# A change to a kernel

A Trainium2 kernel in Tile. Each change is traced through the code before it is run; then its result is given, and at the end why.

## The inputs

From the reference program:

~~~python
D_MODEL = 1024
BATCH = 1
SEQ = 256
DEPTH = 1
N_META = 16
BLOCK = 128
LEAD_PAD = BLOCK - N_META
SB_HEAD_DIM = 64
SB_WIDTH = D_MODEL // 2
SB_HEADS = SB_WIDTH // SB_HEAD_DIM
HG_HEAD_DIM = 128
HG_WIDTH = D_MODEL - SB_WIDTH
HG_HEADS = HG_WIDTH // HG_HEAD_DIM
MIX_WIDTH = SB_WIDTH + HG_WIDTH
IN_SPLITS = [SB_WIDTH, SB_WIDTH, SB_WIDTH, HG_WIDTH, HG_WIDTH, HG_WIDTH, HG_WIDTH]
IN_PROJ_WIDTH = sum(IN_SPLITS)
N_GROUPS = 4
EXPERTS_PER_GROUP = 8
N_EXPERTS = N_GROUPS * EXPERTS_PER_GROUP
TOP_K_IN_GROUP = 2
EXPERT_FF = D_MODEL // 2
MOE_BLOCK = 128
EPS = 1e-6
DEPTH_2 = 2
N_MEM = 256
HEAD_DIM = 64
MAIN_W = 3 * D_MODEL // 4
N_HEADS = MAIN_W // HEAD_DIM
MEM_HEADS = 4
MEM_W = D_MODEL - MAIN_W
MEM_HEAD_DIM = MEM_W // MEM_HEADS
MIX_W = MAIN_W + MEM_W
NSA_KV_HEADS = 1
NSA_KV_W = NSA_KV_HEADS * HEAD_DIM
CMP_LEN = 32
CMP_STRIDE = 16
CMP_HIDDEN = 4 * HEAD_DIM
SLC_BLOCK = 64
SLC_TOPK = 16
WINDOW = 512
NSA_Q_CHUNK = 64
FORCE_SCORE = 1.0e4
MOBA_BLOCK = 256
def setup_inputs(seed=0):
    out = dict(first_inputs(seed))
    for name, value in second_inputs(seed + 1).items():
        if name != "x":
            out[name + "_2"] = value
    return out
def setup_inputs(seed=0):
    import zlib
    import numpy as np
    out = dict(_drawn_inputs(seed))
    spreads = {}
    factors = {'hg_gain': 3.282,
     'g_ffn': 2.777,
     'b_router_group': 7.214,
     'b_router_expert': 6.059,
     'g_final': 2.701,
     'a_cmp_pe_k_2': 8.0,
     'a_cmp_w1_k_2': 3.085,
     'a_cmp_w2_k_2': 3.262,
     'a_cmp_pe_v_2': 6.098,
     'a_w_mem_kv_2': 2.828,
     'b_w_mem_kv_2': 2.88,
     'ffn_conv_b_2': 8.0}
    for name, (base, spread) in spreads.items():
        noise = np.random.default_rng([zlib.crc32(name.encode()), seed]).standard_normal(out[name].shape)
        drawn = base * np.exp(spread * noise) if base else spread * noise
        out[name] = jnp.asarray(drawn.astype(out[name].dtype))
    for name, factor in factors.items():
        out[name] = (out[name] * factor).astype(out[name].dtype)
    return out
~~~

## The kernel

This version passes the check below. Parts that the changes do not touch are left out, as marked.

~~~python
from contextlib import ExitStack
import numpy as np
import concourse.bass as bass
import concourse.tile as tile
from concourse import mybir
F32 = mybir.dt.float32
F32R = mybir.dt.float32r
I32 = mybir.dt.int32
U32 = mybir.dt.uint32
AF = mybir.ActivationFunctionType
ALU = mybir.AluOpType
AX = mybir.AxisListType
# ... lines 13 to 19 stand in the diff
def shape_consts():
    p = np.arange(128)[:, None] % 64
# ... lines 22 to 30 left out
    K = Ctx()
    nc = K.nc = tc.nc
    K.tc, K.I, K.out, K.tap = tc, I, out, tap
    def mm(o, a, b, start, stop):
        return nc.tensor.matmul(o, a, b, start=start, stop=stop, skip_group_check=True)
    def bank():
        return K.psp.tile([128, 512], F32, name="ps", tag="ps")
    def wtile():
        return K.ring.tile([128, 4096], F32, name="wt", tag="wt")
    def rpow(dst, src, scale, eps, on=nc.gpsimd):
        n = dst.shape[-1]
        on.tensor_scalar(out=dst, in0=src, scalar1=scale, scalar2=eps, op0=ALU.mult, op1=ALU.add)
        return nc.gpsimd.tensor_tensor(out=dst, in0=dst, in1=K.mhalf[:, 0:n], op=ALU.pow).ins
    def split(src, dims, dst=None, on=nc.vector):
        wh, wl = dst or (K.wsp.tile([128, 1024], F32R, name=n, tag=n) for n in ("wh", "wl"))
        n = 1
        for d in dims:
            n *= d
        wh, wl = [t[:, 0:n].rearrange("p (a b) -> p a b", a=dims[0]) for t in (wh, wl)]
        with ExitStack() as es:
            if K.nbehind:
                K.nbehind -= 1
                for i in K.behind:
                    es.enter_context(tc.issue_after(i))
            nc.scalar.copy(wh, src)
            on.tensor_tensor(out=wl, in0=src, in1=wh.bitcast(F32), op=ALU.subtract)
        return wh, wl
    def pulse(n, ps=None):
        ps = ps or bank()
        for _ in range(n):
            mm(ps[:, 384:512], K.ident, K.ident, True, True)
    K.nbehind = 0
    K.pulse = pulse
    K.mm, K.bank, K.wtile, K.rpow, K.split = mm, bank, wtile, rpow, split
    return K
def mixer(K):
    nc, tc, I, tap, mm, bank, rpow, split = K.nc, K.tc, K.I, K.tap, K.mm, K.bank, K.rpow, K.split
    ident, epsr, h = K.ident, K.epsr, K.h
    V = nc.vector
# ... lines 70 to 72 left out
    a1 = p2.enter_context(tc.tile_pool(name="a1", bufs=1))
    early = ExitStack()
    e1 = early.enter_context(tc.tile_pool(name="e1", bufs=1))
    meta = e1.tile([16, D], F32, name="meta")
    xin = I["x"][0].rearrange("(t p) d -> p t d", p=128)
    nc.sync.dma_start(h[:, 0], xin[:, 0])
    nc.scalar.dma_start(meta, I["meta_tokens"])
    nc.scalar.dma_start(h[:, 1], xin[:, 1])
    nc.scalar.preload_act_table_set("sigmoid_and_others")
# ... lines 82 to 90 stand in the diff
    quarters = [w_in[:, :, 512 * s + 128 * c:512 * s + 128 * c + 128] if s not in (2, 5) else
                w_in[:, 2 * c:2 * c + 2, 512 * s:512 * s + 512] for s in (4, 3, 6, 0, 1, 2, 5) for c in range(4)]
    quarters += [w_out[:, k:k + 1] for k in W_OUT]
    qtile = K.wtile()
    views, loads = [], []
    def refill():
        n = len(views)
        if n < len(quarters):
            q = quarters[n]
# ... lines 100 to 117 stand in the diff
                            fill=0.0, base=0, channel_multiplier=1)
    negone = a1.tile([128, 128], F32, name="negone")
    V.memset(negone, -1.0)
    bd64 = a1.tile([128, 128], F32, name="bd64")
# ... lines 122 to 128 left out
    metri = a1.tile([128, 128], F32, name="metri")
    V.memset(metri, 0.0)
    am = a1.tile([128, 8, 32], F32, name="am")
    V.memset(am, 0.0)
# ... lines 133 to 144 stand in the diff
    def parts():
        pend.append(next(stream))
        return pend.pop(0)
    an = e1.tile([128, 2, D], F32, name="an")
    mq = e1.tile([16, D], F32, name="mq")
    ssq, rstd = ([a1.tile([128, 1], F32, name=f"{n}{t}") for t in range(3)] for n in ("ssq", "rstd"))
    V.memset(ssq[2], 1.0)
    gmix = a1.tile([128, 8], F32, name="gmix")
    par = a1.tile([128, 24], F32, name="par")
    sbg = par[:, 8:12]
# ... lines 155 to 190 stand in the diff
                                       in1=ah[:, k].bitcast(F32), op0=ALU.mult, op1=ALU.subtract)
    begun = ExitStack()
    for i in (a, b):
        begun.enter_context(tc.issue_after(i.ins))
    with tc.issue_after(K.late):
        for j in range(4):
            nc.gpsimd.affine_select(out=metri[32 * j:32 * j + 32, 32 * j:32 * j + 32],
                                    in_=negone[32 * j:32 * j + 32, 0:32], pattern=[[-1, 32]],
                                    compare_op=ALU.is_ge, fill=0.0, base=0, channel_multiplier=1)
            nc.gpsimd.affine_select(out=metri[32 * j:32 * j + 32, 32 * j:32 * j + 32],
                                    in_=metri[32 * j:32 * j + 32, 32 * j:32 * j + 32], pattern=[[0, 32]],
# ... lines 202 to 231 stand in the diff
            po = bank()
            for k in range(8):
                mm(po[:, 0:n], wh[:, k], ah[:, k, c0:], k == 0, False)
# ... lines 235 to 240 stand in the diff
        V.memset(dstm, 0.0)
        po = [bank() for _ in range(2)]
        pm = bank()
        for kp in range(4):
            (wh, wl), wt = parts()
            for kk in range(2):
                k = 2 * kp + kk
                for t in range(2):
                    ts = slice(16 + 128 * t, 144 + 128 * t)
# ... lines 250 to 269 left out
    def evac_f(c, po):
        s1 = a3.tile([128, 272], F32, name="s1", tag="kq", bufs=2)
        nc.scalar.activation(lf[:, c], po, AF.Sigmoid)
        nc.scalar.activation(s1, po, AF.Sigmoid, scale=-1.0)
        V.tensor_scalar(out=hkm[:, c], in0=s1[:, 0:16], scalar1=omlb[:, c:c + 1], scalar2=None, op0=ALU.mult)
        V.tensor_scalar(out=hk[:, c], in0=s1[:, 16:272], scalar1=omlb[:, c:c + 1], scalar2=None, op0=ALU.mult)
    last = []
    def evac_silu(dst):
        def f(c, po):
# ... lines 279 to 290 stand in the diff
    behind.enter_context(tc.issue_after(getattr(tab, "ins", tab)))
    hv = a4.tile([128, 2, 512], F32, name="hv", tag="hv")
    hvm = a4.tile([128, 4, 128], F32, name="hvm")
    kmA = a3.tile([128, 4, 32], F32, name="kmA")
    kmB = a3.tile([128, 4, 32], F32, name="kmB")
# ... lines 296 to 299 left out
    def hg_scan():
        for c in range(4):
            nc.scalar.activation(lf[:, c], lf[:, c], AF.Ln, scale=omlb[:, c:c + 1], bias=lb[:, c:c + 1])
            for (dst, o, n) in ((bcm[:, c], 0, 16), (bc[:, c, 0:128], 16, 128), (bc[:, c, 128:256], 144, 128)):
                V.tensor_tensor_scan(out=dst, data0=ones[:, 0:n], data1=lf[:, c, o:o + n], initial=0.0,
                                     op0=ALU.mult, op1=ALU.add)
    def hg_inter():
# ... lines 307 to 313 stand in the diff
        nc.scalar.activation(dec.unsqueeze(2), bc[:, :, 127:128], AF.Exp)
        V.tensor_tensor(out=kmB[:, :, 0:16], in0=kmA[:, :, 0:16], in1=dec.unsqueeze(2).to_broadcast([128, 4, 16]),
                        op=ALU.mult)
        qi = st["qi"] = a3.tile([128, 4, 256], F32, name="qi", tag="kq", bufs=2)
        nc.scalar.activation(qi, bc, AF.Exp)
        V.tensor_tensor(out=qi, in0=qi, in1=hq, op=ALU.mult)
        kx = st["kx"] = a2.tile([128, 4, 128], F32, name="kx", tag="spe")
        V.tensor_tensor(out=kx, in0=bc[:, :, 127:128].to_broadcast([128, 4, 128]), in1=bc[:, :, 0:128], op=ALU.subtract)
        nc.scalar.activation(kx, kx, AF.Exp)
        V.tensor_tensor(out=kx, in0=kx, in1=hk[:, :, 0:128], op=ALU.mult)
# ... lines 324 to 400 left out
        V.scalar_tensor_tensor(out=s[:, 0:n], in0=z, scalar=0.0, in1=e, op0=ALU.max, op1=ALU.add)
# ... lines 402 to 404 left out
        nc.gpsimd.affine_select(out=v, in_=v, pattern=[[0, 2], [1, 128]], compare_op=ALU.is_gt,
                                fill=0.0, base=0, channel_multiplier=-1)
# ... lines 407 to 452 left out
                w = a2.tile([128, 512], F32, name="wA", tag="wA")
# ... lines 454 to 456 left out
                w = a2.tile([128, 512], F32, name="wB", tag="wB")
# ... lines 458 to 463 left out
    def sb_pv(qd):
        def f():
            wA, wB = st["w", qd]
            qs = US[qd]
            ob = bank()
            for i in range(2):
# ... lines 470 to 474 left out
                for u in range(2):
                    hd = 2 * c + u
                    mm(o_[u][:, 128:256], sv[:, 1, 64 * hd:64 * hd + 64], wB[u][:, 128 * i:128 * i + 128], False, False)
                for u in range(2):
                    mm(o_[u], svm[qs, c, 64 * u:64 * u + 64], wB[u][qs, ci], False, True)
# ... lines 480 to 492 stand in the diff
             [lev_mm(5), sb_z(1), lambda: sb_pv(0)()()], [lev_prep(6)],
             [lev_mm(6), lev_mm(7), hg_done, sb_corr(1)], [sb_exp(1), hg_scores]]
    proj_T(16, lambda c, po: nc.scalar.mul(qT[:, c], po, 0.125))
# ... lines 496 to 501 left out
    rest = [hg_pv(0), hg_pv(1)]
    rest.pop(0)()
    rest.append(sb_pv(1)())
# ... lines 505 to 535 stand in the diff
    K.wsp1.close()
def norm_mix(nc, bank, mm, pool, ob, avg, epsr, gains, gate, mixh, mixl, c0):
    sq = pool.tile([128, 512], F32, name="sq", tag="spe")
    nc.scalar.activation(sq, ob, AF.Square)
    def rest():
        ms = bank()
        mm(ms, avg, sq, True, True)
        rs = pool.tile([128, 512], F32, name="rs", tag="sps", bufs=4)
        nc.scalar.activation(rs, ms, AF.Ln, bias=epsr)
        nc.scalar.activation(rs, rs, AF.Exp, scale=-0.5)
        for i in range(2):
            s = slice(256 * i, 256 * i + 256)
            nc.vector.scalar_tensor_tensor(out=rs[:, s], in0=ob[:, s], scalar=gains[i], in1=rs[:, s], op0=ALU.mult, op1=ALU.mult)
        r3 = rs.rearrange("p (a b) -> p a b", a=2)
        if gate is not None:
            nc.vector.tensor_tensor(out=r3, in0=r3, in1=gate, op=ALU.mult)
        nc.scalar.copy(mixh[:, c0:c0 + 2], r3)
        nc.vector.tensor_tensor(out=mixl[:, c0:c0 + 2], in0=r3, in1=mixh[:, c0:c0 + 2].bitcast(F32), op=ALU.subtract)
# ... lines 554 to 556 left out
BOOST = 5
def expert_stream(K):
    nc, I = K.nc, K.I
    wg_d, wu_d, wd_d = (I[n][0] for n in ("w_expert_gate", "w_expert_up", "w_expert_down"))
# ... lines 561 to 563 left out
    for g in range(8):
        for kk in range(4):
# ... lines 566 to 570 left out
        if g in (1, 3):
            w = I["a_w_mem_kv_2" if g == 1 else "b_w_mem_kv_2"]
            seq.append(w[0].rearrange("(k p) f -> p k f", p=128))
    tiles = []
    def fetch(n):
        while len(tiles) < min(n, len(seq)):
# ... lines 577 to 583 stand in the diff
                t = K.spare.tile([128, 4096], F32, name="st", tag="st")
            else:
                t = K.wtile()
            v = t[:, 0:s.shape[1] * s.shape[2]].rearrange("p (a b) -> p a b", a=s.shape[1])
            if i < len(seq) - 1:
                nc.sync.dma_start(v, s)
            else:
                for hs in (slice(0, 512), slice(512, 1024)):
                    K.last_load = nc.sync.dma_start(v[:, :, hs], s[:, :, hs])
            tiles.append(v)
    pos = [0]
    def take():
        fetch(pos[0] + 1)
# ... lines 597 to 602 stand in the diff
    wg_d, wu_d, wd_d = (I[n][0] for n in ("w_expert_gate", "w_expert_up", "w_expert_down"))
    es = ExitStack()
    K.sp = K.ctx.enter_context(tc.tile_pool(name="sp", bufs=1))
# ... lines 606 to 652 stand in the diff
    def sm(name, n, dt=F32, pool=None):
        return (pool or mpre).tile([128, 2, n], dt, name=name)
    gl, el = lg[:, :, 0:4], lg[:, :, 4:36]
    gmax = sm("gmax", 1)
    V.tensor_reduce(out=gmax, in_=gl, axis=AX.X, op=ALU.max)
    ge = sm("ge", 4)
    V.tensor_tensor(out=ge, in0=gl, in1=gmax.to_broadcast([128, 2, 4]), op=ALU.subtract)
    nc.scalar.activation(ge, ge, AF.Exp)
    pg = sm("pg", 1)
    V.tensor_reduce(out=pg, in_=ge, axis=AX.X, op=ALU.add)
    V.reciprocal(pg, pg)
    gi = sm("gi", 4)
    V.tensor_tensor(out=gi, in0=gl, in1=gmax.to_broadcast([128, 2, 4]), op=ALU.is_lt)
    V.scalar_tensor_tensor(out=gi, in0=gi, scalar=100.0, in1=iota[:, 0:4].unsqueeze(1).to_broadcast([128, 2, 4]),
                           op0=ALU.mult, op1=ALU.add)
    gsel = sm("gsel", 1)
    V.tensor_reduce(out=gsel, in_=gi, axis=AX.X, op=ALU.min)
    goh = sm("goh", 4)
    V.tensor_tensor(out=goh, in0=iota[:, 0:4].unsqueeze(1).to_broadcast([128, 2, 4]), in1=gsel.to_broadcast([128, 2, 4]),
                    op=ALU.not_equal)
    em = sm("em", 32)
    for t in range(2):
        V.scalar_tensor_tensor(out=em[:, t].rearrange("p (g e) -> p g e", g=4),
                               in0=goh[:, t].unsqueeze(2).to_broadcast([128, 4, 8]), scalar=-1e30,
                               in1=el[:, t].rearrange("p (g e) -> p g e", g=4), op0=ALU.mult, op1=ALU.add)
# ... lines 678 to 680 left out
        V.max(out=v8[:, t], in_=em[:, t])
        V.max_index(out=i8[:, t], in_max=v8[:, t], in_values=em[:, t])
# ... lines 683 to 686 left out
    V.tensor_tensor(out=e2, in0=v8[:, :, 1:2], in1=v8[:, :, 0:1], op=ALU.subtract)
    nc.scalar.activation(e2, e2, AF.Exp)
    V.tensor_scalar(out=gt[:, :, 0:1], in0=e2, scalar1=1.0, scalar2=None, op0=ALU.add)
    V.reciprocal(gt[:, :, 0:1], gt[:, :, 0:1])
    V.tensor_tensor(out=gt[:, :, 0:1], in0=gt[:, :, 0:1], in1=pg, op=ALU.mult)
    V.tensor_tensor(out=gt[:, :, 1:2], in0=gt[:, :, 0:1], in1=e2, op=ALU.mult)
    oh = sm("oh", 64, pool=mp)
    oh4 = oh.rearrange("p t (j e) -> p t j e", j=2)
    for t in range(2):
        V.tensor_tensor(out=oh4[:, t], in0=iota[:, 0:32].unsqueeze(1).to_broadcast([128, 2, 32]),
                        in1=idx[:, t].unsqueeze(2).to_broadcast([128, 2, 32]), op=ALU.is_equal)
    ohs = sm("ohs", 32)
    V.tensor_tensor(out=ohs, in0=oh4[:, :, 0], in1=oh4[:, :, 1], op=ALU.add)
# ... lines 700 to 709 left out
        V.tensor_tensor(out=rk[:, t].rearrange("p (j e) -> p j e", j=2), in0=oh4[:, t],
                        in1=pr[:, 32 * t:32 * t + 32].unsqueeze(1).to_broadcast([128, 2, 32]), op=ALU.mult)
    rank = sm("rank", 2)
    V.tensor_reduce(out=rank, in_=rk.rearrange("p t (j e) -> p t j e", j=2), axis=AX.X, op=ALU.add)
    nofit = sm("nofit", 2, pool=mp)
    V.tensor_scalar(out=nofit, in0=rank, scalar1=float(CAP), scalar2=4096.0, op0=ALU.is_ge, op1=ALU.mult)
    slot = mp.tile([128, 2, 2], F32, name="slot")
    V.scalar_tensor_tensor(out=slot, in0=idx, scalar=float(CAP), in1=rank, op0=ALU.mult, op1=ALU.add)
    slotted = V.tensor_tensor(out=slot, in0=slot, in1=nofit, op=ALU.add)
    gate = mp.tile([128, 2, 2], F32, name="gate")
    V.tensor_copy(gate, gt)
    tap("slot", slot)
    tap("gate", gate)
# ... lines 723 to 762 stand in the diff
                        for hf in range(2):
                            hs_ = h[:, t, 512 * hf:512 * hf + 512]
                            V.scalar_tensor_tensor(out=hs_, in0=py[t][hf], scalar=gcol, in1=hs_, op0=ALU.mult, op1=ALU.add)
    def gather(b):
        s = slot
        if b:
            s = m2.tile([128, 2, 2], F32, name="sb", tag="sb")
            V.tensor_scalar(out=s, in0=slot, scalar1=-256.0 * b, scalar2=None, op0=ALU.add)
        ohb = m2.tile([128, 2, 256], F32R, name="ohb", tag="ohb")
        gw = m2.tile([128, 2, 256], F32, name="gw", tag="gw")
        tmp = m2.tile([128, 2, 256], F32, name="tmp", tag="tmp")
        for t in range(2):
            V.tensor_scalar(out=tmp[:, t], in0=iota, scalar1=s[:, t, 0:1], scalar2=None, op0=ALU.is_equal)
            picked = V.scalar_tensor_tensor(out=ohb[:, t], in0=iota, scalar=s[:, t, 1:2], in1=tmp[:, t],
# ... lines 777 to 784 stand in the diff
            V.scalar_tensor_tensor(out=gw[:, t], in0=tmp[:, t], scalar=gate[:, t, 0:1], in1=gw[:, t],
# ... lines 786 to 804 left out
        ps = bank()
# ... lines 806 to 813 left out
    V.tensor_reduce(out=cmax, in_=pc[:, 0:32], axis=AX.X, op=ALU.max)
    over = mp.tile([128, 1], I32, name="over")
    V.tensor_scalar(out=over, in0=cmax, scalar1=float(CAP), scalar2=None, op0=ALU.is_gt)
    gov = mp.tile([128, 2, 32], F32, name="gov")
    V.scalar_tensor_tensor(out=nofit, in0=nofit, scalar=1.0 / 4096, in1=gt, op0=ALU.mult, op1=ALU.mult)
    for t in range(2):
        V.tensor_tensor(out=rk[:, t].rearrange("p (j e) -> p j e", j=2), in0=oh4[:, t],
                        in1=nofit[:, t].unsqueeze(2).to_broadcast([128, 2, 32]), op=ALU.mult)
    V.tensor_tensor(out=gov, in0=rk[:, :, 0:32], in1=rk[:, :, 32:64], op=ALU.add)
    cur = None
    for g in range(8):
# ... lines 825 to 829 left out
        for kk in range(4):
            for j in range(2):
                w = take()
                for c in range(2):
                    k = 2 * kk + c
# ... lines 835 to 840 stand in the diff
        if g2 == 1 and g < 7:
            nxt = gather(g // 2 + 1)
        hs = K.m2b.tile([128, 512], F32, name="hs", tag="hs")
        nc.scalar.activation(hs, pgu[0], AF.Silu)
        V.tensor_tensor(out=hs, in0=hs, in1=pgu[1], op=ALU.mult)
# ... lines 846 to 848 left out
        hT = K.m2b.tile([128, 4, 128], F32, name="hT", tag="hT")
# ... lines 850 to 869 left out
        for hf in range(2):
            nc.scalar.copy(ye[:, hf], pd[hf])
        for t in range(2):
            for hf in range(2):
# ... lines 874 to 882 stand in the diff
    def tail(first):
# ... lines 884 to 887 left out
        junk = m2.tile([128, 8, 256], F32, name="fjunk", tag="xe")
# ... lines 889 to 897 left out
        def factor(t):
            f = fr[:, t:t + 1]
            V.scalar_tensor_tensor(out=f, in0=ss[:, t, 1:2], scalar=1.0 / D, in1=ss[:, t, 0:1], op0=ALU.mult, op1=ALU.add)
            K.late = nc.gpsimd.tensor_tensor(out=f, in0=f, in1=K.mhalf[:, 0:1], op=ALU.pow).ins
            V.tensor_scalar(out=dg[:, t, 0:128], in0=ident, scalar1=f, scalar2=None, op0=ALU.mult)
# ... lines 903 to 967 left out
        K.behind = [a.ins, b.ins]
# ... lines 969 to 974 left out
NH = 12
DFF = 2816
NF = 22
LEAD = 5
# ... lines 979 to 986 left out
    oh = np.zeros((33, 384), np.float32)
# ... lines 988 to 997 left out
def early_loads(K, gffT):
    nc, I, rs = K.nc, K.I, K.rs
    K.wr = rs.tile([128, 8, 36], F32, name="wr")
    nc.gpsimd.dma_start(K.wr[:, :, 0:4], I["w_router_group"][0].rearrange("(k p) e -> p k e", p=128))
    nc.gpsimd.dma_start(K.wr[:, :, 4:36], I["w_router_expert"][0].rearrange("(k p) e -> p k e", p=128))
    for k in range(8):
        nc.gpsimd.tensor_scalar(out=K.wr[:, k], in0=K.wr[:, k], scalar1=gffT[:, k:k + 1], scalar2=None, op0=ALU.mult)
    K.br = rs.tile([128, 36], F32, name="br")
    nc.gpsimd.dma_start(K.br[:, 0:4], I["b_router_group"].to_broadcast([128, 4]))
    nc.gpsimd.dma_start(K.br[:, 4:36], I["b_router_expert"].to_broadcast([128, 32]))
    K.gfx = K.con.tile([128, 8], F32, name="gfx")
    nc.gpsimd.dma_start(K.gfx.rearrange("p (k c) -> p k c", c=2), I["g_ffn"][0].rearrange("(k p c) -> p k c", p=128, c=2))
    K.gfT = K.con.tile([128, 8], F32, name="gfT")
    nc.vector.tensor_copy(K.gfT, gffT)
    K.pe = rs.tile([32, 128], F32, name="pe")
    nc.gpsimd.dma_start(K.pe[0:16], I["a_cmp_pe_k_2"][0].rearrange("(j l) d -> j (l d)", l=2))
    nc.gpsimd.dma_start(K.pe[16:32], I["a_cmp_pe_v_2"][0].rearrange("(j l) d -> j (l d)", l=2))
    K.cn = rs.tile([128, 2, 128], F32, name="cn")
    for i in range(2):
        nc.gpsimd.dma_start(K.cn[0:66, i], I["ffn_conv_w_2"][i].rearrange("w (c p) -> (w c) p", p=128))
        nc.gpsimd.dma_start(K.cn[66:88, i], I["ffn_conv_b_2"][i:i + 1].rearrange("o (c p) -> (o c) p", p=128))
# ... lines 1019 to 1025 stand in the diff
    rl = a1.tile([33, NH], F32R, name="rl")
    nc.vector.tensor_copy(rh, rb)
    nc.vector.tensor_tensor(out=rl, in0=rb, in1=rh.bitcast(F32), op=ALU.subtract)
# ... lines 1029 to 1035 stand in the diff
    nc, bank, ident, con = K.nc, K.bank, K.ident, K.con
    K.swap = con.tile([128, 128], F32, name="swap")
    with K.tc.issue_after(K.late):
        nc.gpsimd.tensor_copy(K.swap[:, 0:64], ident[:, 64:128])
# ... lines 1040 to 1104 left out
def second(K, tail):
# ... lines 1106 to 1137 left out
    K.lnp = es.enter_context(tc.tile_pool(name="lnp", bufs=1, side="right"))
    s2 = es.enter_context(tc.tile_pool(name="s2", bufs=2))
# ... lines 1140 to 1227 left out
    def final_norm(po, gb, bb):
        ov = K.out.rearrange("(t p) d -> p t d", p=128)
        for t in range(2):
            st = s2.tile([128, 2, 6], F32, name="bst", tag="bst")
            for hf in range(2):
                s = h[:, t, HF[hf]]
                V.scalar_tensor_tensor(out=s, in0=s, scalar=ALPHA, in1=po[t][hf], op0=ALU.mult, op1=ALU.add)
                V.bn_stats(out=st[:, hf], in_=s)
            mv = s2.tile([128, 2], F32, name="bmv", tag="bmv")
            V.bn_aggr(out=mv, in_=st)
            rs = s2.tile([128, 1], F32, name="brs", tag="brs")
            rpow(rs, mv[:, 1:2], 1.0, LN_EPS, V)
            for hs in HF:
                s = h[:, t, hs]
                V.scalar_tensor_tensor(out=s, in0=s, scalar=mv[:, 0:1], in1=gb[:, hs], op0=ALU.subtract, op1=ALU.mult)
                V.scalar_tensor_tensor(out=s, in0=s, scalar=rs, in1=bb[:, hs], op0=ALU.mult, op1=ALU.add)
                nc.sync.dma_start(ov[:, t, hs], s)
    def natural(po, parts, first, last, t):
        ts = slice(128 * t, 128 * t + 128)
        for hf in range(2):
            for ah, al, wh, wl in parts:
                mm(po[t][hf], ah[:, ts], wh[:, hf], first, False)
                mm(po[t][hf], al[:, ts], wh[:, hf], False, False)
                mm(po[t][hf], ah[:, ts], wl[:, hf], False, last and ah is parts[-1][0])
    tiles = {}
    def chunk(i, f):
# ... lines 1254 to 1259 left out
        wa, wb, wo = tiles[i, q]
# ... lines 1261 to 1268 left out
    def layer(i, before):
        ls = ExitStack()
        at = ls.enter_context(tc.tile_pool(name="at", bufs=1))
# ... lines 1272 to 1668 left out
    def ffn(i, before):
        fs = ExitStack()
        s3 = fs.enter_context(tc.tile_pool(name="s3", bufs=2))
# ... lines 1672 to 1741 left out
def build(tc, I, out, tap=None):
# ... lines 1743 to 1745 left out
    with ctx:
        con = K.con = ctx.enter_context(tc.tile_pool(name="con", bufs=1))
# ... lines 1748 to 1752 left out
        K.ident = con.tile([128, 128], F32, name="ident")
        nc.gpsimd.memset(K.ident, 1.0)
        nc.gpsimd.affine_select(out=K.ident, in_=K.ident, pattern=[[1, 128]], compare_op=ALU.is_equal,
                                fill=0.0, base=0, channel_multiplier=-1)
        K.epsr = con.tile([128, 1], F32, name="epsr")
        nc.vector.memset(K.epsr, EPS)
        K.mhalf = con.tile([128, 4], F32, name="mhalf")
# ... lines 1760 to 1766 stand in the diff
        second(K, moe(K))
_INS = [
    'x', 'meta_tokens', 'lb_logits', 'g_mix', 'w_in', 'sb_gain', 'hg_gain', 'w_out', 'g_ffn', 'w_router_group',
# ... lines 1770 to 1790 left out
~~~

## The check

Each version is built for the chip and then run in the instruction-level simulator with its race detector on. The run must end, and the outputs must be finite and agree with the reference within bounds. A version can fail by a data race, a semaphore race, a deadlock, NaN or inf, wrong values, a read of memory that it has not written, or a refusal by the build. The simulator fills memory that was never written with NaN and refuses most reads of bytes that still belong to an earlier tile. Tile gives a tile its slot at its first write; tiles of one tag take their slots in the order in which the code first writes them, while other ready work may be reordered; a deadlock over slots is found when the kernel is built.

## Change 1, to the kernel above

~~~diff
--- before.py
+++ after.py
@@ -13,7 +13,8 @@
 PSUM = bass.MemoryType.PSUM
 DRAM = bass.MemoryType.DRAM
 D = 1024
-PA, PB = 24, 6
+AHEAD = (18, 21, 23, 25)
+POOLED = (0, 12, 14, 16)
 EPS = 1e-6
 LEVELS = (64, 32, 16, 8, 4, 2, 1)
 W_OUT = (0, 1, 4, 5, 6, 7, 2, 3)
@@ -82,9 +83,7 @@
     expert_stream(K)
     gm = e1.tile([8, 128], F32, name="gm")
     nc.sync.dma_start(gm, I["g_mix"].rearrange("o (c p) -> (o c) p", p=128))
-    prm = e1.tile([24, 128], F32, name="prm")
     rb = a1.tile([33, NH], F32, name="rb")
-    oh = e1.tile([33, 384], F32, name="oh")
     V.memset(rb, 1e30)
     w_in = I["w_in"][0].rearrange("(k p) f -> p k f", p=128)
     w_out = I["w_out"][0].rearrange("(k p) f -> p k f", p=128)
@@ -100,18 +99,8 @@
             v = qtile[:, 1024 * (n % 4):1024 * (n % 4) + 1024].rearrange("p (a b) -> p a b", a=q.shape[1])
             loads.append(nc.sync.dma_start(v, q))
             views.append(v)
-    def small(dst, src):
-        nc.sync.dma_start(dst, src.rearrange("o (c p) -> (o c) p", p=128))
-    refill()
-    refill()
-    small(prm[0:8], I["lb_logits"])
-    refill()
-    small(prm[8:12], I["sb_gain"])
-    small(prm[12:16], I["hg_gain"])
-    small(prm[16:24], I["g_ffn"])
-    refill()
-    nc.sync.dma_start(rb[0:32], I["rel_bias_2"])
-    nc.sync.dma_start(oh, I["c_rel"])
+    for _ in range(4):
+        refill()
     negtri = a1.tile([128, 128], F32, name="negtri")
     nc.gpsimd.memset(negtri, -1.0)
     nc.gpsimd.affine_select(out=negtri, in_=negtri, pattern=[[-1, 128]], compare_op=ALU.is_ge,
@@ -133,12 +122,12 @@
     def weights():
         for n in range(28):
             v = views[n]
-            yield split(v, v.shape[1:], on=nc.gpsimd if n == 0 else V), v
+            yield split(v, v.shape[1:], on=nc.gpsimd if n in POOLED else V), v
             if n < 20:
                 refill()
-            if n in (18, 21, 24):
+            if n in AHEAD:
                 with tc.issue_after(loads[-1].ins):
-                    K.fetch(n // 3 - 5)
+                    K.fetch(AHEAD.index(n) + 1)
         yield None
     stream = weights()
     pend = []
@@ -155,36 +144,33 @@
     hgg = par[:, 12:16]
     ah = a0.tile([128, 8, 272], F32R, name="ah")
     al = a0.tile([128, 8, 272], F32R, name="al")
-    ohr = a1.tile([33, 384], F32R, name="ohr")
     def factor(t):
         return rpow(rstd[t], ssq[t], 1.0 / D, EPS, V)
     def scale(t):
         V.tensor_scalar(out=an[:, t], in0=h[:, t], scalar1=rstd[t], scalar2=None, op0=ALU.mult)
     with tc.manual_schedule():
-        K.pulse(PA)
+        pss = [bank() for _ in range(8)]
+        pp = pss[7][:, 272:280]
+        K.pulse(12, pss[7])
         V.tensor_tensor_reduce(out=mq, in0=meta, in1=meta, scale=1.0, scalar=0.0, op0=ALU.mult, op1=ALU.add,
                                accum_out=ssq[2][0:16])
-        factor(2)
         for t in range(2):
             nc.scalar.activation(an[:, t], h[:, t], AF.Square, accum_out=ssq[t])
         factor(0)
-        V.tensor_scalar(out=meta, in0=meta, scalar1=rstd[2][0:16], scalar2=None, op0=ALU.mult)
-        pp = bank()
-        nc.tensor.transpose(pp[:, 0:8], gm, ident[0:8, 0:8])
-        V.tensor_copy(gmix, pp[:, 0:8])
+        factor(2)
         scale(0)
         K.late = factor(1)
+        nc.tensor.transpose(pp, gm, ident[0:8, 0:8])
+        V.tensor_copy(gmix, pp)
+        V.tensor_scalar(out=meta, in0=meta, scalar1=rstd[2][0:16], scalar2=None, op0=ALU.mult)
         scale(1)
         pend.append(next(stream))
-        pss = [bank() for _ in range(8)]
         for t in range(2):
             for k in range(8):
-                ks = slice(128 * k, 128 * k + 128)
-                if t == 0:
-                    nc.tensor.transpose(pss[k][:, 0:16], meta[:, ks], ident[0:16, 0:16])
-                nc.tensor.transpose(pss[k][:, 16 + 128 * t:144 + 128 * t], an[:, t, ks], ident)
+                nc.tensor.transpose(pss[k][:, 16 + 128 * t:144 + 128 * t], an[:, t, 128 * k:128 * k + 128], ident)
             if t == 0:
-                K.pulse(PB, pss[7])
+                for k in range(8):
+                    nc.tensor.transpose(pss[k][:, 0:16], meta[:, 128 * k:128 * k + 128], ident[0:16, 0:16])
         for k in range(8):
             a = nc.scalar.activation(ah[:, k], pss[k][:, 0:272], AF.Copy, scale=gmix[:, k:k + 1])
             b = V.scalar_tensor_tensor(out=al[:, k], in0=pss[k][:, 0:272], scalar=gmix[:, k:k + 1],
@@ -202,30 +188,43 @@
                                     compare_op=ALU.is_ge, fill=0.0, base=15, channel_multiplier=-1)
     am_ = nc.gpsimd.tensor_tensor(out=am[:, :, 0:16], in0=ah[:, :, 0:16].bitcast(F32), in1=al[:, :, 0:16].bitcast(F32),
                                   op=ALU.add)
-    pp = bank()
-    nc.tensor.transpose(pp[:, 0:24], prm, ident[0:24, 0:24])
-    V.tensor_copy(par, pp[:, 0:24])
-    V.tensor_copy(ohr, oh)
     early.close()
-    with tc.issue_after(getattr(am_, "ins", am_)):
-        early_loads(K, par[:, 16:24])
     mixh, mixl = ah[:, :, 16:272], al[:, :, 16:272]
     a2 = p2.enter_context(tc.tile_pool(name="a2", bufs=2))
+    prm = a2.tile([24, 128], F32, name="prm", tag="wA")
+    oh = a2.tile([33, 384], F32, name="oh", tag="wB")
+    ohr = a2.tile([33, 384], F32R, name="ohr", tag="wA")
+    tb = a2.tile([NH, 384], F32, name="tb", tag="wB")
+    for o, n, src in ((0, 8, "lb_logits"), (8, 4, "sb_gain"), (12, 4, "hg_gain"), (16, 8, "g_ffn")):
+        nc.sync.dma_start(prm[o:o + n], I[src].rearrange("o (c p) -> (o c) p", p=128))
+    nc.sync.dma_start(rb[0:32], I["rel_bias_2"])
+    nc.sync.dma_start(oh, I["c_rel"])
+    K.boost, K.boostp = ExitStack(), []
+    def boost(n):
+        K.boostp += n * [K.boost.enter_context(tc.tile_pool(name=f"boost{len(K.boostp)}", bufs=n, side="right"))]
+    boost(1)
     p3, p4 = ExitStack(), ExitStack()
     a3 = p3.enter_context(tc.tile_pool(name="a3", bufs=1, side="right"))
     a4 = p4.enter_context(tc.tile_pool(name="a4", bufs=1))
     lbx = a1.tile([128, 4], F32, name="lbx")
     lb = a1.tile([128, 4], F32, name="lb")
     omlb = a1.tile([128, 4], F32, name="omlb")
-    V.tensor_tensor(out=lbx, in0=par[:, 0:4], in1=par[:, 4:8], op=ALU.subtract)
-    nc.scalar.activation(lb, lbx, AF.Sigmoid)
-    V.tensor_scalar(out=omlb, in0=lb, scalar1=-1.0, scalar2=1.0, op0=ALU.mult, op1=ALU.add)
-    work = [[] for _ in range(11)] + [[lambda: biases(K, a1, rb, ohr)]]
+    def parameters():
+        pp = bank()
+        nc.tensor.transpose(pp[:, 0:24], prm, ident[0:24, 0:24])
+        V.tensor_copy(par, pp[:, 0:24])
+        V.tensor_tensor(out=lbx, in0=par[:, 0:4], in1=par[:, 4:8], op=ALU.subtract)
+        nc.scalar.activation(lb, lbx, AF.Sigmoid)
+        V.tensor_scalar(out=omlb, in0=lb, scalar1=-1.0, scalar2=1.0, op0=ALU.mult, op1=ALU.add)
+        V.tensor_copy(ohr, oh)
+        with tc.issue_after(getattr(am_, "ins", am_)):
+            early_loads(K, par[:, 16:24])
+    work = [[] for _ in range(11)] + [[lambda: biases(K, a1, rb, ohr, tb)]]
     def fill():
         if work:
             for f in work.pop(0):
                 f()
-    def proj_T(c0, evac):
+    def proj_T(c0, evac, first=None):
         n = 272 - c0
         for c in range(4):
             (wh, wl), _ = parts()
@@ -235,6 +234,8 @@
                 mm(po[:, 0:n], wh[:, k], al[:, k, c0:], False, False)
             for k in range(8):
                 mm(po[:, 0:n], wl[:, k], ah[:, k, c0:], False, k == 7)
+            if first and c == 0:
+                first()
             evac(c, po[:, 0:n])
             fill()
     def proj_N(dst, dstm):
@@ -279,12 +280,11 @@
             last.append(nc.scalar.activation(dst[:, c], po, AF.Sigmoid))
             V.tensor_tensor(out=dst[:, c], in0=dst[:, c], in1=po, op=ALU.mult)
         return f
-    proj_T(0, evac_f)
+    proj_T(0, evac_f, parameters)
     proj_T(16, evac_silu(hq))
     proj_T(16, evac_silu(sg))
     cmk = a3.tile([128, 7, 64], F32, name="cmk")
     nc.sync.dma_start(cmk, I["c_lev"].rearrange("p (l j) -> p l j", l=7))
-    begun.close()
     with tc.issue_after(getattr(last[-1], "ins", last[-1])):
         tab = nc.scalar.preload_act_table_set("natural_log_exp_and_others")
     behind = ExitStack()
@@ -307,7 +307,7 @@
         dec = a3.tile([128, 4], F32, name="dec")
         V.memset(kmA, 0.0)
         V.memset(kmB, 0.0)
-        em = a3.tile([128, 4, 16], F32, name="em")
+        em = a2.tile([128, 4, 16], F32, name="em", tag="wB")
         V.tensor_tensor(out=em, in0=bcm[:, :, 15:16].to_broadcast([128, 4, 16]), in1=bcm, op=ALU.subtract)
         nc.scalar.activation(em, em, AF.Exp)
         V.tensor_tensor(out=kmA[:, :, 0:16], in0=hkm, in1=em, op=ALU.mult)
@@ -480,13 +480,10 @@
             return norm_mix(nc, bank, mm, a2, ob, bd64, epsr, [sbg[:, 2 * qd + i:2 * qd + i + 1] for i in range(2)],
                             None, mixh, mixl, 2 * qd)
         return f
-    def boost(n):
-        K.boostp.append((K.boost.enter_context(tc.tile_pool(name=f"boost{len(K.boostp)}", bufs=n, side="right")), n))
     def hg_done():
         p3.close()
-        K.boost, K.boostp = ExitStack(), []
         boost(1)
-        K.fetch(4)
+        K.fetch(5)
     work += [[hg_scan], [hg_inter], [hg_inter_mm, lev_prep(0)], [lev_mm(0)],
              [lev_prep(1)], [lev_mm(1), lev_prep(2)], [lev_mm(2)], [lev_prep(3)],
              [sb_z(0), lev_mm(3)], [lev_prep(4)], [lev_mm(4), sb_corr(0)], [lev_prep(5), sb_exp(0)],
@@ -505,31 +502,35 @@
     rest.pop(0)()
     p4.close()
     boost(1)
-    K.fetch(5)
+    K.fetch(6)
     rest.pop(0)()
     behind.close()
+    begun.close()
     p2.close()
     prepare_small(K)
     po = [[bank() for _ in range(2)] for _ in range(2)]
     parts = {}
     for n, k in enumerate(W_OUT):
-        parts[k] = split(views[28 + n].rearrange("p a (b c) -> p (a b) c", b=2), (2, 512))
+        dst = [K.mpre.tile([128, 1024], F32R, name=f"wo{x}") for x in "hl"] if n == 7 else None
+        parts[k] = split(views[28 + n].rearrange("p a (b c) -> p (a b) c", b=2), (2, 512), dst)
         refill()
         if n == 3:
-            boost(BOOST - 2)
+            boost(BOOST - 3)
             K.fetch(3 + BOOST)
+            router = router_logits(K)
         for t in (range(2) if n < 6 else () if n == 6 else (0, 1)):
-            for k_ in (W_OUT[6:] if n == 7 else (k,)):
-                wh, wl = parts[k_]
-                ts = slice(128 * t, 128 * t + 128)
-                for hf in range(2):
+            ts = slice(128 * t, 128 * t + 128)
+            for hf in range(2):
+                for k_ in (W_OUT[6:] if n == 7 else (k,)):
+                    wh, wl = parts[k_]
                     mm(po[t][hf], mixh[:, k_, ts], wh[:, hf], k_ == W_OUT[0], False)
                     mm(po[t][hf], mixl[:, k_, ts], wh[:, hf], False, False)
                     mm(po[t][hf], mixh[:, k_, ts], wl[:, hf], False, k_ == W_OUT[7])
-    for t in range(2):
-        for hf in range(2):
-            hs = slice(512 * hf, 512 * hf + 512)
-            V.tensor_tensor(out=h[:, t, hs], in0=h[:, t, hs], in1=po[t][hf], op=ALU.add)
+            if n == 7:
+                for hf in range(2):
+                    hs = slice(512 * hf, 512 * hf + 512)
+                    V.tensor_tensor(out=h[:, t, hs], in0=h[:, t, hs], in1=po[t][hf], op=ALU.add)
+                router(t)
     tap("h", h)
     K.fetch(4 + BOOST)
     p1.close()
@@ -577,7 +578,7 @@
             i = len(tiles)
             s = seq[i]
             if 3 <= i < 3 + BOOST:
-                t = K.boostp[min(i - 3, 2)][0].tile([128, 4096], F32, name="bt", tag="bt")
+                t = K.boostp[i - 3].tile([128, 4096], F32, name="bt", tag="bt")
             elif i == K.RING + BOOST + 4:
                 t = K.m2b.tile([128, 4096], F32, name="st", tag="st")
             elif i == K.RING + BOOST:
@@ -597,6 +598,43 @@
         pos[0] += 1
         return tiles[pos[0] - 1]
     K.take, K.fetch = take, fetch
+def router_logits(K):
+    nc, tc, mm, bank, h = K.nc, K.tc, K.mm, K.bank, K.h
+    V = nc.vector
+    K.pre = ExitStack()
+    mpre = K.mpre = K.pre.enter_context(tc.tile_pool(name="mpre", bufs=1, side="right"))
+    K.rstd = K.rs.tile([128, 2], F32, name="mrstd")
+    K.tri = mpre.tile([128, 128], F32, name="tri")
+    nc.gpsimd.memset(K.tri, 1.0)
+    nc.gpsimd.affine_select(out=K.tri, in_=K.tri, pattern=[[1, 128]], compare_op=ALU.is_gt, fill=0.0, base=0,
+                            channel_multiplier=-1)
+    K.one = mpre.tile([128, 128], F32, name="one")
+    V.memset(K.one, 1.0)
+    K.lg = mpre.tile([128, 2, 36], F32, name="lg")
+    ssq = [mpre.tile([128, 2], F32, name=f"mssq{hf}") for hf in range(2)]
+    def logits(t):
+        hT, junk = (K.wsp.tile([128, 1024], F32R, name=n, tag=n).bitcast(F32) for n in ("wh", "wl"))
+        s0, s1, r = ssq[0][:, t:t + 1], ssq[1][:, t:t + 1], K.rstd[:, t:t + 1]
+        for hf in range(2):
+            hs = slice(512 * hf, 512 * hf + 512)
+            nc.scalar.activation(junk[:, hs], h[:, t, hs], AF.Square, accum_out=ssq[hf][:, t:t + 1])
+            if hf == 0:
+                nc.gpsimd.tensor_scalar(out=s0, in0=s0, scalar1=1.0 / D, scalar2=EPS, op0=ALU.mult, op1=ALU.add)
+            ps = bank()
+            for k in range(4):
+                nc.tensor.transpose(ps[:, 128 * k:128 * k + 128], h[:, t, 512 * hf + 128 * k:512 * hf + 128 * k + 128],
+                                    K.ident)
+            if hf:
+                nc.scalar.copy(hT[:, hs], ps)
+            else:
+                V.tensor_copy(hT[:, hs], ps)
+        V.scalar_tensor_tensor(out=r, in0=s1, scalar=1.0 / D, in1=s0, op0=ALU.mult, op1=ALU.add)
+        nc.gpsimd.tensor_tensor(out=r, in0=r, in1=K.mhalf[:, 0:1], op=ALU.pow)
+        pl = bank()
+        for k in range(8):
+            K.last = mm(pl[:, 0:36], hT[:, 128 * k:128 * k + 128], K.wr[:, k], k == 0, k == 7)
+        V.scalar_tensor_tensor(out=K.lg[:, t], in0=pl[:, 0:36], scalar=r, in1=K.br, op0=ALU.mult, op1=ALU.add)
+    return logits
 def moe(K):
     nc, tc, I, tap, mm, bank, rpow, take = K.nc, K.tc, K.I, K.tap, K.mm, K.bank, K.rpow, K.take
     ident, h = K.ident, K.h
@@ -606,47 +644,23 @@
     mp = es.enter_context(tc.tile_pool(name="mp", bufs=1))
     K.spare = mp
     K.fetch(K.RING + BOOST + 1)
-    pre = ExitStack()
-    mpre = pre.enter_context(tc.tile_pool(name="mpre", bufs=1))
+    pre, mpre = K.pre, K.mpre
     V = nc.vector
     iota = mp.tile([128, 8 * CAP], F32, name="iota")
     nc.gpsimd.iota(iota, pattern=[[1, 8 * CAP]], base=0, channel_multiplier=0, allow_small_or_imprecise_dtypes=True)
-    tri = mpre.tile([128, 128], F32, name="tri")
-    nc.gpsimd.memset(tri, 1.0)
-    nc.gpsimd.affine_select(out=tri, in_=tri, pattern=[[1, 128]], compare_op=ALU.is_gt, fill=0.0, base=0,
-                            channel_multiplier=-1)
-    one = mpre.tile([128, 128], F32, name="one")
-    V.memset(one, 1.0)
-    junk = mpre.tile([128, D], F32, name="mjunk")
-    ssq = mpre.tile([128, 2], F32, name="mssq")
-    rstd = mp.tile([128, 2], F32, name="mrstd")
+    tri, one, lg, rstd = K.tri, K.one, K.lg, K.rstd
     mh = K.sp.tile([128, 2, D], F32R, name="mh", tag="xh")
     ml = K.sp.tile([128, 2, D], F32R, name="ml", tag="xl")
-    hT = mpre.tile([128, 8, 256], F32, name="mhT")
-    for t in range(2):
-        for hf in range(2):
-            ps = bank()
-            for k in range(4):
-                nc.tensor.transpose(ps[:, 128 * k:128 * k + 128], h[:, t, 512 * hf + 128 * k:512 * hf + 128 * k + 128], ident)
-            o = hT[:, 4 * hf:4 * hf + 4, 128 * t:128 * t + 128]
-            if hf:
-                V.tensor_copy(o, ps.rearrange("p (a b) -> p a b", a=4))
-            else:
-                nc.scalar.copy(o, ps.rearrange("p (a b) -> p a b", a=4))
-        nc.scalar.activation(junk, h[:, t], AF.Square, accum_out=ssq[:, t:t + 1])
-        rpow(rstd[:, t:t + 1], ssq[:, t:t + 1], 1.0 / D, EPS)
-    lg = mpre.tile([128, 2, 36], F32, name="lg")
     HV = [(slice(None), t, slice(512 * hf, 512 * hf + 512)) for t in range(2) for hf in range(2)]
     for o in HV:
         nc.scalar.activation(mh[o], h[o], AF.Copy, scale=rstd[:, o[1]:o[1] + 1])
+    tap("lg", lg)
+    with tc.issue_after(K.last.ins):
+        K.pulse(10)
     for t in range(2):
-        pl = bank()
-        for k in range(8):
-            a = mm(pl[:, 0:36], hT[:, k, 128 * t:128 * t + 128], K.wr[:, k], k == 0, k == 7)
-        V.scalar_tensor_tensor(out=lg[:, t], in0=pl[:, 0:36], scalar=rstd[:, t:t + 1], in1=K.br, op0=ALU.mult, op1=ALU.add)
-    tap("lg", lg)
-    with tc.issue_after(a.ins):
-        K.pulse(10)
+        o, x = HV[2 * t + 1], ml[:, t, 512:1024].bitcast(F32)
+        nc.gpsimd.tensor_scalar(out=x, in0=h[o], scalar1=rstd[:, t:t + 1], scalar2=None, op0=ALU.mult)
+        nc.gpsimd.tensor_tensor(out=ml[o], in0=x, in1=mh[o].bitcast(F32), op=ALU.subtract)
     def rest(o):
         V.scalar_tensor_tensor(out=ml[o], in0=h[o], scalar=rstd[:, o[1]:o[1] + 1], in1=mh[o].bitcast(F32),
                                op0=ALU.mult, op1=ALU.subtract)
@@ -723,40 +737,38 @@
     pre.close()
     ms = ExitStack()
     m2 = ms.enter_context(tc.tile_pool(name="m2", bufs=1))
-    def overflow():
+    def overflow(w):
         flag = nc.values_load(over[0:1, 0:1], min_val=0, max_val=1)
-        def tmp(tag):
-            return K.wsp.tile([128, 1024], F32R, name=tag, tag=tag).bitcast(F32)
+        mT = w[:, 0:2048].rearrange("p (k t) -> p k t", k=8)
+        wg, wu = (w[:, 2048 + 1024 * i:3072 + 1024 * i] for i in range(2))
+        k8 = "p (k f) -> p k f"
         with tc.If(flag != 0):
             with tc.tile_pool(name="ov", bufs=1) as ov:
-                mT = [tmp("wh").rearrange("p (k t) -> p k t", k=4) for _ in range(2)]
                 for t in range(2):
-                    m = tmp("wh")
-                    V.tensor_tensor(out=m, in0=mh[:, t].bitcast(F32), in1=ml[:, t].bitcast(F32), op=ALU.add)
+                    V.tensor_tensor(out=wg, in0=mh[:, t].bitcast(F32), in1=ml[:, t].bitcast(F32), op=ALU.add)
                     for k in range(8):
                         ps = bank()
-                        nc.tensor.transpose(ps[:, 0:128], m[:, k * 128:(k + 1) * 128], ident)
-                        V.tensor_scalar(out=mT[k // 4][:, k % 4, 128 * t:128 * t + 128], in0=ps[:, 0:128],
+                        nc.tensor.transpose(ps[:, 0:128], wg[:, k * 128:(k + 1) * 128], ident)
+                        V.tensor_scalar(out=mT[:, k, 128 * t:128 * t + 128], in0=ps[:, 0:128],
                                         scalar1=K.gfT[:, k:k + 1], scalar2=None, op0=ALU.mult)
                 with tc.For_i(0, NE, 1) as e:
                     py = [[bank() for _ in range(2)] for _ in range(2)]
                     for f in range(4):
                         fs = slice(128 * f, 128 * f + 128)
-                        wg, wu = [tmp("wl").rearrange("p (k f) -> p k f", k=8) for _ in range(2)]
-                        wd = tmp("wl")
-                        nc.sync.dma_start(wg, wg_d[bass.ds(e, 1), :, fs].rearrange("o (k p) f -> p (o k) f", p=128))
-                        nc.sync.dma_start(wu, wu_d[bass.ds(e, 1), :, fs].rearrange("o (k p) f -> p (o k) f", p=128))
-                        nc.sync.dma_start(wd, wd_d[bass.ds(e, 1), fs].rearrange("o p f -> (o p) f"))
+                        for x, d in ((wg, wg_d), (wu, wu_d)):
+                            nc.sync.dma_start(x.rearrange(k8, k=8),
+                                              d[bass.ds(e, 1), :, fs].rearrange("o (k p) f -> p (o k) f", p=128))
                         pz = bank()
-                        for j, w in ((0, wg), (1, wu)):
+                        for j, x in ((0, wg), (1, wu)):
                             for k in range(8):
-                                mm(pz[:, 256 * j:256 * j + 256], w[:, k], mT[k // 4][:, k % 4], k == 0, k == 7)
-                        hs = ov.tile([128, 256], F32, name="ohs_")
+                                mm(pz[:, 256 * j:256 * j + 256], x.rearrange(k8, k=8)[:, k], mT[:, k], k == 0, k == 7)
+                        nc.sync.dma_start(wg, wd_d[bass.ds(e, 1), fs].rearrange("o p f -> (o p) f"))
+                        hs = wu[:, 0:256]
                         nc.scalar.activation(hs, pz[:, 0:256], AF.Silu)
                         V.tensor_tensor(out=hs, in0=hs, in1=pz[:, 256:512], op=ALU.mult)
                         for t in range(2):
                             for hf in range(2):
-                                mm(py[t][hf], hs[:, 128 * t:128 * t + 128], wd[:, 512 * hf:512 * hf + 512], f == 0, f == 3)
+                                mm(py[t][hf], hs[:, 128 * t:128 * t + 128], wg[:, 512 * hf:512 * hf + 512], f == 0, f == 3)
                     for t in range(2):
                         gcol = ov.tile([128, 1], F32, name="gcol")
                         V.tensor_copy(gcol, gov[:, t, bass.ds(e, 1)])
@@ -777,8 +789,8 @@
                                             op0=ALU.is_equal, op1=ALU.add)
         if b == 0:
             with tc.issue_after(picked.ins):
-                for o in sorted(HV, key=lambda o: o[2].start):
-                    rest(o)
+                for t in range(2):
+                    rest(HV[2 * t])
         for t in range(2):
             V.tensor_scalar(out=gw[:, t], in0=iota, scalar1=s[:, t, 1:2], scalar2=gate[:, t, 1:2],
                             op0=ALU.is_equal, op1=ALU.mult)
@@ -835,6 +847,8 @@
                     for e in range(4):
                         mm(pgu[j][32 * e:32 * e + 32], xe[:, k, 128 * g2 + 32 * e:128 * g2 + 32 * e + 32],
                            w[:, e, 512 * c:512 * c + 512], k == 0, k == 7)
+                if g == kk == j == 0:
+                    overflow(w.rearrange("p a b -> p (a b)"))
         if g == 0:
             later_pools(K)
             K.m2b = ms.enter_context(tc.tile_pool(name="m2b", bufs=1, side="right"))
@@ -874,9 +888,6 @@
                 add(t, hf, weigh(t, hf))
         if g == 0:
             prepare_mem(K, take())
-        if g == 2:
-            K.fetch(41)
-            overflow()
         if g in (1, 3):
             K.mem_kv(take(), g // 2)
     w = take()
@@ -1019,7 +1030,7 @@
         for j, name in enumerate(("ln1_g_2", "ln1_b_2", "ln2_g_2", "ln2_b_2")):
             nc.gpsimd.dma_start(K.cn[88 + 8 * j:96 + 8 * j, i], I[name][i:i + 1].rearrange("o (c p) -> (o c) p", p=128))
         nc.gpsimd.dma_start(K.cn[120:128, i], I["g_final"].rearrange("(c p) -> c p", p=128))
-def biases(K, a1, rb, ohr):
+def biases(K, a1, rb, ohr, tb):
     nc, mm, bank = K.nc, K.mm, K.bank
     K.scratch = K.dram.tile([NH, 128, 384], F32, name="skew")
     rh = a1.tile([33, NH], F32R, name="rh")
@@ -1029,7 +1040,6 @@
     ps = bank()
     mm(ps[0:NH, 0:384], rh, ohr, True, False)
     mm(ps[0:NH, 0:384], rl, ohr, False, True)
-    tb = a1.tile([NH, 384], F32, name="tb")
     nc.vector.tensor_copy(tb, ps[0:NH, 0:384])
     nc.scalar.dma_start(K.scratch, tb.unsqueeze(1).to_broadcast([NH, 128, 384]))
 def prepare_small(K):
@@ -1760,7 +1770,7 @@
         nc.gpsimd.memset(K.mhalf, -0.5)
         K.ctx = ctx
         K.wsp1 = ExitStack()
-        K.wsp = K.wsp1.enter_context(tc.tile_pool(name="wsp1", bufs=3))
+        K.wsp = K.wsp1.enter_context(tc.tile_pool(name="wsp1", bufs=2))
         K.small = ExitStack()
         K.rs = K.small.enter_context(tc.tile_pool(name="rs", bufs=1, side="right"))
         mixer(K)
~~~

### Trace

1. The hunks in order.
- Constants: `AHEAD`, `POOLED` replace `PA, PB`.
- `prm`, `oh` leave `e1`; their loads leave the first refills.
- `weights()`: four subtracts on GpSimd; `K.fetch(1..4)` at n = 18, 21, 23, 25.
- Manual block: eight `ps` banks first; `pp` and the pulse share `pss[7]`.
- `prm`, `ohr` on tag `wA`, `oh`, `tb` on tag `wB` of `a2` (bufs=2); `boost(1)` early; `parameters()` deferred into `proj_T`.
- `begun.close()` moves later; `em` goes to `wB`.
- Boost bookkeeping: `fetch(5)`, `fetch(6)`, `boost(BOOST - 3)`, index `K.boostp[i - 3]`.
- w_out loop: `dst` in `mpre` for n = 7; `router(t)` after the adds into `h`.
- `router_logits`: `hT`, `junk` from `K.wsp`; `K.rstd` in `K.rs`.
- `moe`: upper halves of `ml` on GpSimd, lower halves by `rest`.
- `overflow(w)`: scratch in a weight tile, called at g = kk = j = 0.
- `biases` takes `tb`; `wsp1` bufs 3 to 2.

2. Bank `pss[7]`. Columns: pulse 384:512, `pp` 272:280, meta 0:16, tokens 16:272. Disjoint. Does a later write spoil `pp`? `V.tensor_copy(gmix, pp)` precedes the token transposes, Tile serialises two engines on one tile's bank, and the Trainium skill's page "PSUM — Partial Sum Buffer" says `first_mm` clears bits, not data. Nothing accumulates in this bank. Eight banks are live, as in the old code, and no ninth is asked for inside the block. `rstd[2]` is written by `factor(2)` before `meta` is scaled.

3. `wsp1` with two slots in the projections. `parts()` appends split n+1 and pops split n, so the live pair is n and n+1. Split n+2 waits for the matmuls of n, which need only split n. No cycle. For n in `POOLED` the operands are all SBUF, legal on GpSimd, and Tile orders `wl` after `wh`.

4. Tags `wA`, `wB`. `wA`: `prm` slot 0, `ohr` slot 1. `prm` is released by the transpose in `parameters()`, `ohr` by `biases` at fill 12. `wB`: `oh`, then `tb` (fill 12), then `em` (`hg_inter`, fill 14), which takes the slot of `oh`, freed by `V.tensor_copy(ohr, oh)`. The later `w` tiles wait on `tb`'s DMA to scratch and on `em`'s multiply into `kmA`, neither of which needs them. Sizes are 512 B, 1536 B and 256 B against 2048 B per slot. `omlb` is written in `first()` before `evac(0)` reads it.

5. Boost indices. `n * [pool]` opens one pool per call. List lengths are 1 (early), 2 (`hg_done`), 3 (after `p4.close()`), 5 (`boost(2)`). `fetch(4)` reaches i = 3, index 0; `fetch(5)` index 1; `fetch(6)` index 2; `fetch(8)` indices 3 and 4, one pool with bufs=2. All in range. On the right side `boost0` opens before `a3`, and `p3.close()` precedes `boost1`. `K.RING` is left out; the old code also held i = 0..2 in the ring, here by n = 23.

6. The w_out loop. At n = 6 `parts[2]` takes one wsp slot. At n = 7 `dst` lies in `mpre`, created at n = 3. `router(0)` takes `wh`, `wl` in the other slot, whose n = 5 readers are already issued. `router(1)` needs one of the two slots, and that of `parts[2]` is freed by the t = 1 matmuls written before it. Each `po[t][hf]` still gets all eight chunks, starting at `W_OUT[0]` and stopping at k_ = 3, last in the inner loop. Banks: four `po` plus three per call, seven at most before releases. `mpre` holds 4096·2 + 512·2 + 288 B and small tiles; the right-side total cannot be formed from the printed lines.

7. `logits(t)`. `s0` becomes sum0/D + EPS, `r` = sum1/D + `s0`, then power −0.5: the old `rpow`. `hT[:, 128k:128k+128]` is chunk k of token tile t, matching `K.wr[:, k]`. `h[:, t]` is read after both adds. `K.rstd` lives in `K.rs`; it is read in `moe` by `mh`, the GpSimd pair and `rest` in `gather(0)`. The close of `K.small` is left out.

8. `ml`. GpSimd writes `HV[1]`, `HV[3]` in place: `x` = h·rstd, then `x` − `mh`, same partitions. `rest` covers `HV[0]`, `HV[2]`. All four quarters are written. The product is rounded once before the subtract, an fp32 rounding. An F32R output from GpSimd already stands in `split` for n = 0.

9. Does `overflow(w)` destroy live weights? The call follows the `for c in range(2)` loop or sits at its level: the hunk indents `if g == kk == j == 0:` by 16 spaces, the level of `for c`. Both c = 0 and c = 1 have read `w[:, e, 0:1024]`, so the tile is spent. `w` is 4×1024 = 4096 floats: `mT` 0:2048, `wg` 2048:3072, `wu` 3072:4096. Inside, `wg` is refilled with `wd` after the `pz` matmuls, and `hs` overwrites `wu[:, 0:256]` after `pz` is complete; Tile tracks these within the tile. `mh`, `ml`, `over`, `gov` are written before the g loop; the lower halves of `ml` come from `gather(0)`, in left-out lines 806 to 813.

10. Is an accumulation group open across the call? `pgu[0]` has received k = 0 and 1 of eight. The block uses other `bank()` tiles, and two live tiles never share a bank, so its starts leave `pgu[0]`'s bits alone. Bank count: `pgu[0]` is live across the `If`; `pgu[1]` is not yet written, so it has no slot. Inside the loop `py` needs four and `pz` one, five of seven free at best. Leftover banks from `gather(0)` are released by readers that do not depend on the block, as far as printed.

11. Can the `If` as a discrete unit wait on something behind it? It needs `over`, `mh`, `ml`, `gov`, `K.gfT`, the reads of `w` and `h`, all written earlier in code. The adds into `h` inside now precede the expert adds; addition order only. The ring slot of `w` is released after the block, and the next fetch into it is written later. The removed `K.fetch(41)` only prefetched; `take()` calls `fetch(pos[0] + 1)` itself. Tiles i = `K.RING + BOOST` and i = `K.RING + BOOST + 4` depend on `K.RING`; `K.m2b` is created at the end of g = 0's first phase, after 8 takes, with `fetch(K.RING + BOOST + 1)` unchanged.

12. Weighing. No printed line gives a certain fault. The possible ones, in order: SBUF space, since `boost0` (16 KiB) now lives beside `a3` and `a4` while `wsp1` frees only 8192 B, and `tb`, `ohr`, `em` free 1536 + 1536 + 256 B; that is a net growth near 5 KiB at a peak that cannot be summed. Next come pool closing order on the right side and a slot cycle around the `If`. The riskiest new access is the overwrite of `w` in `overflow`, closed by the call standing after `for c in range(2)`. The forecast is a pass.

Verdict before the run: it passes the check (chance of passing: 62 in 100).

### Result

The version deadlocked.

~~~text
DeadlockException: Deadlock detected!
Tile ps_2123 (needed by I-2118, BassTileConditionalBlock from kernel.py::745) is waiting for a slot of tag 'ps' (without tag= or offset=, a tile's tag is its name) of pool 'psp' (bufs=8); only 1 of that tag's slots is held (by ps_2094), but this control-flow block can't start until as many are free as its body uses.
Tile sb_3521 (needed by I-3522, InstTensorScalarPtr from kernel.py::782) is waiting for a slot of tag 'sb' (without tag= or offset=, a tile's tag is its name) of pool 'm2' (bufs=1); all of that tag's slots are held by sb_3038.
Tile ohb_3040 (needed by I-3044, InstTensorScalarPtr from kernel.py::788) is waiting for a slot of tag 'ohb' (without tag= or offset=, a tile's tag is its name) of pool 'm2' (bufs=1); all of that tag's slots are held by ohb_2557.
Tile gw_3041 (needed by I-3047, InstTensorScalarPtr from kernel.py::795) is waiting for a slot of tag 'gw' (without tag= or offset=, a tile's tag is its name) of pool 'm2' (bufs=1); all of that tag's slots are held by gw_2558.
Tile wt_2418 (needed by I-2419, InstDMACopy from kernel.py::590) is waiting for a slot of tag 'wt' (without tag= or offset=, a tile's tag is its name) of pool 'ring' (bufs=4); all of that tag's slots are held by wt_1006, wt_1190, wt_1915, wt_2408.
If the tiles on a line above must be live at the same time, raise bufs= for their tag or give some of them another tag.
  line 1797, in kernel: with tile.TileContext(nc) as tc:
~~~

## Trying a fix

The first line of the message says block I-2118 waits for `ps` slots although only ps_2094 is held: with bufs=8, its body therefore needs all eight. Its 16 transposes and the `py`/`pz` banks are written on that tag. At g = kk = j = 0, ps_2094 is `pgu[0]`, whose only release is `Silu` after eight k. `hs` for that lies in `K.m2b`, opened after `later_pools`, which likely needs the boost tiles spent; those include `pgu[1]` weights, and `pgu[1]` is first written behind the block. Step 10 counted peak use, not the block's demand. The `sb`, `ohb`, `gw` and `wt` lines are followers. The call must stand where no bank is live. After the multiply that forms `hs`, both `pgu` are read; `tiles[0]` is a spent ring tile, whereas the last `w` is a boost tile.

~~~diff
--- before.py
+++ after.py
@@ -849,5 +849,5 @@
                            w[:, e, 512 * c:512 * c + 512], k == 0, k == 7)
                 if g == kk == j == 0:
-                    overflow(w.rearrange("p a b -> p (a b)"))
+                    spent = w.rearrange("p a b -> p (a b)")
         if g == 0:
             later_pools(K)
@@ -858,4 +858,6 @@
         nc.scalar.activation(hs, pgu[0], AF.Silu)
         V.tensor_tensor(out=hs, in0=hs, in1=pgu[1], op=ALU.mult)
+        if g == 0:
+            overflow(spent)
         ph = bank()
         for k in range(4):
~~~

Both `pgu` banks have their readers before the block, so all eight slots can come free, and the block needs nothing written after it. The scratch keeps its ring slot longer; the next ring fetch, i = 10, likely stands in the down phase, behind the block. Risks are a bank left live by `later_pools`, an earlier unseen prefetch into the ring, and a numeric or space fault that the deadlock hid. A pass is more likely than not. Chance of passing: 72 in 100.

The patched version was refused by the build.

~~~text
DOES NOT COMPILE: [INTERNAL_ERROR] [NCC_INLA001] Unhandled exception with message: === BIR verification failed ===
Reason: Instruction output is consumed by FP32r matmult I-2044 but is not rounded to FP32r
Instruction: I-1946
Opcode: TensorScalarPtr
Instruction Source: (TensorScalarPtr: I-1946)Source Kernel "kernel:"File "kernel.py",line 662
Output index: 0
Argument AP:
Access Pattern: [[2048,128],[1,512]]
Offset: 512
Memory Location: {ml_1930}@SB<0,100736>(128x8192)#Internal DebugInfo: <ml_1930||[128, 2, 1024]>
[cut]
~~~

### A second try, on top of the first

The deadlock is gone; the run shows another fault that it hid. The build refuses I-1946, a TensorScalarPtr into `ml_1930`: its output is consumed by the FP32r matmult I-2044 without being rounded to FP32r. Offset 512 with 512 elements is the upper half of t = 0. That is the change's `tensor_scalar` on GpSimd, whose `x` is `ml[:, t, 512:1024].bitcast(F32)`: unrounded F32 bytes in a tile that matmuls read as FP32r, although the subtract overwrites them. Step 8 missed this. Writing `x` as F32R would round away the low part that `ml` has to keep, so the product needs an F32 place outside `ml`. The `woh` and `wol` slots of `mpre`, 4096 B each, are spent after the n = 7 matmuls and cost no space. `hT` and `junk` are also bitcast, but only F32 matmuls read `hT`.

~~~diff
--- before.py
+++ after.py
@@ -659,5 +659,5 @@
         K.pulse(10)
     for t in range(2):
-        o, x = HV[2 * t + 1], ml[:, t, 512:1024].bitcast(F32)
+        o, x = HV[2 * t + 1], mpre.tile([128, 512], F32, name=f"mlx{t}", tag="wo" + "hl"[t])
         nc.gpsimd.tensor_scalar(out=x, in0=h[o], scalar1=rstd[:, t:t + 1], scalar2=None, op0=ALU.mult)
         nc.gpsimd.tensor_tensor(out=ml[o], in0=x, in1=mh[o].bitcast(F32), op=ALU.subtract)
~~~

The F32 product now lies in its own tile, and `ml` is written only by the F32R subtract, as `split` already does on GpSimd. Each `mlx` tile of 2048 B waits only for the `wo` matmuls written before it and is read before `pre.close()`, so space and slot order hold. The remaining risk is a further build refusal or a wrong value that this refusal hid, such as in the bitcast `wsp` tiles or the moved block. A pass is likely. Chance of passing: 77 in 100.

The patched version passed the check.

The run confirms that the moved block and the separate product build and pass; the patched version was not run on a chip. Both faults are cured. Given up are the earliest call site and the early reuse of one ring slot. "The call must stand where no bank is live" is too strong: the banks that the block needs only have to be able to come free before it, and using fewer banks inside `overflow` is another way. What `later_pools` closes and where i = 10 is fetched were guesses. That ps_2094 is `pgu[0]`, and why `Silu` could not release it ahead of the block, also rest on left-out lines.

## Why change 1 failed

The deciding rule comes from the message: for a tag of which the body uses only tiles that it creates itself, as with `ps` here, a control-flow block starts only when as many slots are free as its whole body uses, capped at `bufs`, not as many as are live in it at one moment. The kernel before the change called `overflow()` under `if g == 2:` at the end of that trip, after the readers of `pgu`, and passed with as many `bank()` calls.

The second rule comes from the refusal: an arithmetic output, such as that of this `tensor_scalar`, that an FP32r matmul consumes has to be written rounded to FP32r, and a scratch write of this kind through `bitcast(F32)` into the same tile counts, even where a rounded write follows. Before the change `rest` wrote all of `ml` straight through its F32R access pattern, in one instruction for each of its four quarters, with no scratch in the tile.

On a chip. The build stops while the instructions are being ordered, so no program exists and nothing reaches a chip.

The trace in hindsight. Step 10 visited the right place and miscounted: "Inside the loop `py` needs four and `pz` one, five of seven free at best." It counted the banks live at one moment. The printed body shows `pz = bank()` inside a Python `for f in range(4)`, four tiles, so the `For_i` body alone names 4 + 4 = 8. Eight against the seven that step 10 itself left free was the unasked question.

Step 11 asked whether the block could "wait on something behind it" and listed data and the ring slot of `w`, but no bank. It weighed the removed `K.fetch(41)` but not that the old call site had no open `pgu` group. Step 12 ranked "a slot cycle around the `If`" last and named the overwrite of `w` as riskiest; the patched version still overwrites a spent weight tile.

Step 8 checked the rounding of the values and the dtype of the final subtract, but not whether the intermediate write was a legal one for a tile that FP32r matmuls read.

To carry over. When a call containing `tc.If` moves to a point where a tile of a shared tag stays live across it and its last use cannot be scheduled ahead of the block, count every tile of that tag the unrolled body creates, capped at `bufs` (24 such calls passed where the call stood after the readers of `pgu`), not the peak live at once, and compare with `bufs` minus the slots held across the block. Keep unrounded F32 scratch out of a tile that FP32r matmuls read.
